# A change to a kernel

A Trainium2 kernel in raw Bass. Each change is traced through the code before it is run; then its result is given, and at the end why.

## The inputs

From the reference program:

~~~python
D_MODEL = 1024
BATCH = 1
SEQ = 512
DEPTH = 1
CHUNK = 64
HEAD_DIM = 64
SWA_Q_HEADS = 8
SWA_KV_HEADS = 2
SWA_WINDOW = 128
WINDOW_CHUNKS = SWA_WINDOW // CHUNK
SWA_BLOCK = 128
FOX_HEADS = 4
SB_HEADS = 4
ATTN_BLOCK = 128
MIX_HEADS = SWA_Q_HEADS + FOX_HEADS + SB_HEADS
MIX_WIDTH = MIX_HEADS * HEAD_DIM
A_Q = SWA_Q_HEADS * HEAD_DIM
A_KV = SWA_KV_HEADS * HEAD_DIM
B_W = FOX_HEADS * HEAD_DIM
C_W = SB_HEADS * HEAD_DIM
IN_SPLITS = (A_Q, A_KV, A_KV, B_W, B_W, B_W, FOX_HEADS, C_W, C_W, C_W)
IN_WIDTH = A_Q + 2 * A_KV + 3 * B_W + FOX_HEADS + 3 * C_W
N_EXPERTS = 32
TOP_K = 4
D_EXPERT = D_MODEL
SWIGLU_LIMIT = 7.0
SWIGLU_ALPHA = 1.702
EXPERT_BLOCK = 256
EPS = 1e-5
kernel_name = "hybrid_chunk_causal_swa_fox_stickbreak_moe"
_drawn_inputs = setup_inputs
def setup_inputs(seed: int = 0) -> dict:
    key = jax.random.key(seed)
    ks = jax.random.split(key, 20)
    nrm = lambda k, shape, s: jax.random.normal(k, shape, jnp.float32) * s
    d = D_MODEL
    return {
        "x": nrm(ks[0], (BATCH, SEQ, d), 1.0),
        "c": nrm(ks[1], (BATCH, d), 1.0),
        "norm1_gain": 1.0 + nrm(ks[2], (DEPTH, d), 0.05),
        "norm2_gain": 1.0 + nrm(ks[3], (DEPTH, d), 0.05),
        "ada_w": nrm(ks[4], (DEPTH, d, 6 * d), 0.5 * d ** -0.5),
        "ada_b": nrm(ks[5], (DEPTH, 6 * d), 0.02),
        "w_in": nrm(ks[6], (DEPTH, d, IN_WIDTH), d ** -0.5),
        "attn_sinks": nrm(ks[7], (DEPTH, SWA_Q_HEADS), 1.0),
        "forget_bias": 1.0 + nrm(ks[8], (DEPTH, FOX_HEADS), 0.5),
        "mix_out_gain": 1.0 + nrm(ks[9], (DEPTH, MIX_WIDTH), 0.05),
        "w_out": nrm(ks[10], (DEPTH, MIX_WIDTH, d), MIX_WIDTH ** -0.5),
        "router_w": nrm(ks[11], (DEPTH, d, N_EXPERTS), d ** -0.5),
        "router_b": nrm(ks[12], (DEPTH, N_EXPERTS), 0.01),
        "expert_w_gate_up": nrm(ks[13], (DEPTH, N_EXPERTS, d, 2 * D_EXPERT), d ** -0.5),
        "expert_b_gate_up": nrm(ks[14], (DEPTH, N_EXPERTS, 2 * D_EXPERT), 0.02),
        "expert_w_down": nrm(ks[15], (DEPTH, N_EXPERTS, D_EXPERT, d), D_EXPERT ** -0.5),
        "expert_b_down": nrm(ks[16], (DEPTH, N_EXPERTS, d), 0.02),
        "final_gain": 1.0 + nrm(ks[17], (d,), 0.05),
    }
def setup_inputs(seed=0):
    import zlib
    import numpy as np
    out = dict(_drawn_inputs(seed))
    spreads = {}
    factors = {'attn_sinks': 64.0,
     'mix_out_gain': 2.738,
     'router_b': 12.698,
     'expert_b_gate_up': 8.0,
     'expert_b_down': 21.518}
    for name, (base, spread) in spreads.items():
        noise = np.random.default_rng([zlib.crc32(name.encode()), seed]).standard_normal(out[name].shape)
        drawn = base * np.exp(spread * noise) if base else spread * noise
        out[name] = __import__('jax').numpy.asarray(drawn.astype(out[name].dtype))
    for name, factor in factors.items():
        out[name] = (out[name] * factor).astype(out[name].dtype)
    return out
~~~

## The kernel

This version passes the check below. Parts that the changes do not touch are left out, as marked.

~~~python
from contextlib import ExitStack
import concourse.bass as bass
from concourse import mybir
F32 = mybir.dt.float32
F32R = mybir.dt.float32r
I32 = mybir.dt.int32
U32 = mybir.dt.uint32
ALU = mybir.AluOpType
ACT = mybir.ActivationFunctionType
AX = mybir.AxisListType
P = 128
SEQ, D = 512, 1024
NT, NK = SEQ // P, D // P
HD = 64
CW = 512
SWA_Q, SWA_KV, FOX, SB = 8, 2, 4, 4
HEADS = SWA_Q + FOX + SB
NE, TOPK = 32, 4
MAX_PASSES = NE + (SEQ * TOPK - NE) // P
NP_TAB = MAX_PASSES + 1
AB = 3
LIMIT, ALPHA, EPS = 7.0, 1.702, 1e-5
NEG = -1e30
QSCALE = HD ** -0.5
SLOTS = 6
# ... lines 26 to 29 left out
UPC = NK // KQ
# ... lines 31 to 35 left out
C_QA, C_KA, C_VA = 0, 512, 640
C_QF, C_KF, C_VF, C_FL = 768, 1024, 1280, 1536
C_QS, C_KS, C_VS = 1540, 1796, 2052
KB = 1024
def build_program(nc, x, c, norm1_gain, norm2_gain, ada_w, ada_b, w_in, attn_sinks, forget_bias,
                  mix_out_gain, w_out, router_w, router_b, w_gu, b_gu, w_dn, b_dn, final_gain, out):
    ctx = ExitStack()
    with ctx:
        base = (nc.sbuf_base + 31) // 32 * 32
        def at(name, shape, dt, offset):
            return nc.alloc_sbuf_tensor_at(name, shape, dt, offset=base + offset)
        ring = at("ring", [P, SLOTS, NK, CW], F32, 0)
# ... lines 48 to 56 left out
        ones = small("ones", [P, P], F32)
# ... lines 58 to 77 left out
        R1, R2, R3, R4 = R0 + 16 * KB, R0 + 32 * KB, R0 + 48 * KB, R0 + 86 * KB
        x_in = at("x_in", [P, NT, D], F32, R0)
        o = at("o", [P, NT, D], F32, R0)
        h2_row = at("h2_row", [P, NT, D], F32, R0)
        mod1 = at("mod1", [P, 2 * D], F32, R1)
# ... lines 83 to 88 stand in the diff
        h2T = at("h2T", [P, NK, SEQ], F32, R2)
        qaT = at("qaT", [P, 4, SEQ], F32, R3)
        kaT = at("kaT", [P, SEQ], F32, R3 + 8 * KB)
        qfT = at("qfT", [P, 2, SEQ], F32, R3 + 10 * KB)
        kfT = at("kfT", [P, 2, SEQ], F32, R3 + 14 * KB)
# ... lines 94 to 97 left out
        vf = at("vf", [P, NT, 4 * HD], F32, R3 + 29 * KB + 512)
        vs = at("vs", [P, NT, 4 * HD], F32, R3 + 33 * KB + 512)
        mod2 = at("mod2", [P, 4 * D], F32, R3)
        resid = at("resid", [P, NT, D], F32, R3 + 16 * KB)
# ... lines 102 to 113 stand in the diff
        causal_add = at("causal_add", [P, P], F32, R4 + 19 * KB)
        tail = R4 + 20 * KB
        flog = at("flog", [P, NT, FOX], F32, tail)
        fwork = at("fwork", [P, NT, FOX], F32, tail + 64)
        fbias = at("fbias", [P, FOX], F32, tail + 128)
        cumf_col = at("cumf_col", [P, NT, FOX], F32, tail + 160)
# ... lines 120 to 123 left out
        lfox = at("lfox", [P, NT, FOX], F32, tail2 + 256)
        mtmp = at("mtmp", [P, 4], F32, tail2 + 320)
        c_col = at("c_col", [P, 4, NK], F32, tail2 + 352)
        assert base + tail + 224 + 640 <= nc.sbuf_usable_end
# ... lines 128 to 134 stand in the diff
        top = at("top", [P, NT, 8], F32, R3 + 33 * KB + 640)
# ... lines 136 to 189 left out
        bank = [ctx.enter_context(nc.psum_tensor(f"bank{i}", [P, 512], F32)) for i in range(8)]
# ... lines 191 to 193 left out
        mod_dram = nc.dram_tensor("mod_row_dram", [1, 4 * D], F32, kind="Internal").ap()
        def sem(name):
            return ctx.enter_context(nc.semaphore(name))
        ring_loaded = [sem(f"ring_loaded{i}") for i in range(SLOTS)]
        (consts, c_in, x_got, gain_got, mod1_bias, small_got, late_got, x_again, bdn_got, bgu_got) = (sem(n) for n in (
            "consts", "c_in", "x_got", "gain_got", "mod1_bias", "small_got", "late_got", "x_again", "bdn_got", "bgu_got"))
        dve_chain, act_chain = sem("dve_chain"), sem("act_chain")
        c_sig, c_ready = sem("c_sig"), sem("c_ready")
        ssq_ready, var_ready, std_ready = sem("ssq_ready"), sem("var_ready"), sem("std_ready")
# ... lines 203 to 212 stand in the diff
        hss_ready, hstd_ready, o_norm, ot_done, ot_read = (sem(n) for n in ("hss_ready", "hstd_ready", "o_norm", "ot_done", "ot_read"))
        mix_done, mix_read, x2_ready = sem("mix_done"), sem("mix_read"), sem("x2_ready")
        h2_ready, h2t_done, h2t_read, h2_stored = (sem(n) for n in ("h2_ready", "h2t_done", "h2t_read", "h2_stored"))
        router_done, gate_z, gate_e, gates_ready, mask_ready, rank_done, tables_ready = (sem(n) for n in (
# ... lines 217 to 242 left out
        win_v = w_in[0].rearrange("(k p) n -> p k n", p=P)
        wout_v = w_out[0].rearrange("(k p) n -> p k n", p=P)
        PROJ = [(0, "T", t * P, qaT[:, t, :], QSCALE) for t in range(4)]
        PROJ += [
# ... lines 247 to 264 stand in the diff
        proj_chunk, ada2_chunk = [], []
# ... lines 266 to 322 stand in the diff
            with sp.Fori(1, n_passes + 1) as p:
                e_now = sp.value_load(etab_i[0:1, bass.ds(p, 1)], min_val=0, max_val=NE - 1)
                e_before = sp.value_load(etab_i[0:1, bass.ds(p - 1, 1)], min_val=0, max_val=NE - 1)
                done = [sp.snap(p * UTURNS + (i + 1 - UTURNS)) for i in range(UTURNS)]
                before = {v: sp.snap(p * 16 + (v - 1) * 16) for v in sorted(set(load0))}
                with sp.If(e_now != e_before):
                    for ch in range(CHUNKS):
                        src = expert_chunk(e_now, ch)
# ... lines 331 to 339 left out
        def _(pool):
# ... lines 341 to 365 left out
            for h in range(4):
                pool.wait_ge(consts, 15 + h)
# ... lines 368 to 373 stand in the diff
                   allow_small_or_imprecise_dtypes=True).then_inc(consts, 1)
            def fetch_tokens():
                g.indirect_dma_start(
                    out=x_rows[:], out_offset=None, in_=h2_dram, in_offset=bass.IndirectOffsetOnAxis(ap=ids[:, 0:1], axis=0),
                    bounds_check=SEQ - 1, oob_is_err=True).then_inc(x_rows_got, 16)
# ... lines 379 to 419 left out
        def _(sc):
            a = nc.scalar
            chain = [0]
            def link(ins):
                chain[0] += 1
                ins.then_inc(act_chain, 1)
                sc.wait_ge(act_chain, chain[0])
# ... lines 427 to 443 left out
            for n in range(NT):
                for half in range(2):
# ... lines 446 to 466 stand in the diff
                cols = SEQ if kind == "swa" else (n + 1) * P
# ... lines 468 to 482 stand in the diff
                    first = HD if n == 0 else 0
                    sc.wait_ge(max_ready, u + 1)
                    for t in range(4):
                        a.activation(soft[:, b, t * P + first:(t + 1) * P], score[:, b, t * P + first:(t + 1) * P],
                                     ACT.Exp, bias=mrow[:, u, t:t + 1], accum_out=lrow[:, n, t:t + 1]).then_inc(exp_ready, 1)
                    a.activation(sinkd[:, n, :], sinkd[:, n, :], ACT.Exp).then_inc(exp_ready, 1)
                elif kind == "fox":
                    sc.wait_ge(max_ready, u + 1)
                    sc.wait_ge(pt_done, u - AB + 1)
                    a.activation(prob[:, b, 0:cols], score[:, b, 0:cols], ACT.Exp, bias=mrow[:, u, 0:1],
                                 accum_out=lfox[:, n, h:h + 1]).then_inc(tri_ready, 1)
                else:
# ... lines 495 to 509 stand in the diff
            sc.wait_ge(pv_done, NU)
            sc.wait_ge(row_stored, 16 * len(ada2_chunk))
            sc.dma_start(mod2[:], mod_dram.broadcast_to([P, 4 * D])).then_inc(late_got, 16)
# ... lines 513 to 623 left out
        def _(ve):
            v = nc.vector
            chain = [0]
            def link(ins):
                chain[0] += 1
                ins.then_inc(dve_chain, 1)
                ve.wait_ge(dve_chain, chain[0])
            def wide(ap, n, m):
                return ap.unsqueeze(2).broadcast_to([P, n, m])
# ... lines 633 to 655 left out
            for n in range(NT):
                if n >= 2:
                    ve.wait_ge(ht_done, 2 * (n - 1))
                link(v.scalar_tensor_tensor(h_row[:, n % 2], x_in[:, n], rstd[:, n:n + 1], mod1[:, D:2 * D], ALU.mult, ALU.mult))
                v.tensor_tensor(h_row[:, n % 2], h_row[:, n % 2], mod1[:, 0:D], ALU.add).then_inc(h_ready, 1)
            link(v.memset(stay_from[:], 1.0))
# ... lines 662 to 670 stand in the diff
                else:
                    ins = v.scalar_tensor_tensor(acc_m, w, c_col[:, 2, k:k + 1], acc_m, ALU.mult, ALU.add)
                    if k == NK - 1:
                        ins.then_inc(acc_ready, 1)
                    else:
                        link(ins)
# ... lines 677 to 715 stand in the diff
                ve.wait_ge(exp_ready, 5 * (u + 1))
                link(v.tensor_tensor(lrow[:, n, :], lrow[:, n, :], sinkd[:, n, :], ALU.add))
                link(v.reciprocal(lrow[:, n, :], lrow[:, n, :]))
                if u >= AB:
                    ve.wait_ge(pt_done, u - AB + 1)
                v.tensor_tensor(prob[:, b].rearrange("p (t j) -> p t j", t=4)[:, :, first:],
                                soft[:, b].rearrange("p (t j) -> p t j", t=4)[:, :, first:],
                                wide(lrow[:, n, :], 4, P - first), ALU.mult).then_inc(swa_ready, 1)
            def fox_outputs(u):
                kind, n, h = ATT[u]
                if kind == "fox" and h == FOX - 1:
# ... lines 727 to 733 stand in the diff
                diag = slice(n * P, (n + 1) * P)
                if kind == "swa":
# ... lines 736 to 742 stand in the diff
                    link(v.scalar_tensor_tensor(mrow[:, u, :], mtmp[:], -1.0, neg_sink[:], ALU.mult, ALU.min))
                    v.tensor_tensor(sinkd[:, n, :], mrow[:, u, :], neg_sink[:], ALU.subtract).then_inc(max_ready, 1)
                elif kind == "fox":
# ... lines 746 to 752 stand in the diff
                    link(v.tensor_reduce(mtmp[:, 0:1], score[:, b, 0:cols], AX.X, ALU.max))
                    v.tensor_scalar(mrow[:, u, 0:1], mtmp[:, 0:1], -1.0, None, ALU.mult).then_inc(max_ready, 1)
                else:
                    ve.wait_ge(sb_read, u - SB0 + 1)
                    v.tensor_tensor(score[:, b, diag], score[:, b, diag], low_strict[:], ALU.mult).then_inc(score_read, 1)
                    link(v.tensor_tensor(soft[:, b, diag], soft[:, b, diag], tri_incl[:, 0:P], ALU.max))
                    link(v.tensor_tensor_scan(stay_from[:, 0:cols][:, ::-1], soft[:, b, 0:cols][:, ::-1],
                                              ones[:, 0:1].broadcast_to([P, cols]), 1.0, ALU.mult, ALU.mult))
# ... lines 761 to 770 stand in the diff
                ve.wait_ge(o_read_v, NT)
# ... lines 772 to 958 left out
        @block.tensor
# ... lines 960 to 968 stand in the diff
            for i in range(4):
# ... lines 970 to 972 left out
            for n in range(NT):
                pe.wait_ge(h_ready, n + 1)
                for half in range(2):
                    if n >= 2:
                        pe.wait_ge(ht_read, 2 * (n - 2) + half + 1)
                    for k in range(4):
                        kk = 4 * half + k
                        mm = t.transpose(bank[2 + 2 * (n % 2) + half][:, k * P:(k + 1) * P], h_row[:, n % 2, kk * P:(kk + 1) * P], ident[:])
                    mm.then_inc(ht_done, 1)
# ... lines 982 to 1033 stand in the diff
                        for a in range(2):
                            half = slice(HD * a, HD * a + HD)
                            first = HD if n == 0 else 0
                            mm = t.matmul(dst[half, tt * P + first:(tt + 1) * P], qaT[half, tt, n * HD:(n + 1) * HD],
                                          kaT[half, k0:(n + 1) * HD], start=True, stop=True)
                else:
                    q, kk = (qfT, kfT) if kind == "fox" else (qsT, ksT)
                    half = slice(HD * (h % 2), HD * (h % 2) + HD)
                    mm = t.matmul(dst[:, 0:(n + 1) * P], q[half, h // 2, n * P:(n + 1) * P], kk[half, h // 2, 0:(n + 1) * P],
                                  start=True, stop=True)
                mm.then_inc(score_done, 1)
            def transpose_probs(u):
                kind, n, h = ATT[u]
                if kind == "swa":
                    pe.wait_ge(swa_ready, u + 1)
                elif kind == "fox":
# ... lines 1050 to 1058 stand in the diff
                else:
                    for m in range(4 if kind == "swa" else n + 1):
                        mm = t.transpose(dst[:, m * P:(m + 1) * P], prob[:, b, m * P:(m + 1) * P], ident[:])
                mm.then_inc(pt_done, 1)
            def times_values(u):
                kind, n, h = ATT[u]
# ... lines 1065 to 1071 stand in the diff
                    vals = va[:, n // 2] if n % 2 else (va[0:HD, 0] if n == 0 else va_mid[:, n // 2 - 1])
                    q0 = (n % 2) * HD
                    for tt in range(4):
                        for a in range(2):
                            head = tt + 4 * a
                            mm = t.matmul(dst[q0:q0 + HD, head * HD:(head + 1) * HD],
# ... lines 1078 to 1094 stand in the diff
                mm.then_inc(pv_done, 1)
# ... lines 1096 to 1106 stand in the diff
            for n in range(NT):
                pe.wait_ge(o_norm, n + 1)
# ... lines 1109 to 1124 left out
            def router(n):
# ... lines 1126 to 1128 left out
                for k in range(NK):
                    mm = t.matmul(bank[0][:, n * NE:(n + 1) * NE], h2T[:, k, n * P:(n + 1) * P], rw[:, k, :],
                                  start=(k == 0), stop=(k == NK - 1))
                if n == NT - 1:
                    mm.then_inc(router_done, 1)
            for n in range(NT):
# ... lines 1135 to 1145 stand in the diff
                h2_transposed(n)
# ... lines 1147 to 1245 left out
def kernel(**inputs):
# ... lines 1247 to 1252 left out
    for name in _INS:
        a = _np.ascontiguousarray(inputs[name])
        arrays[f"in_{name}_dram"] = a
        args.append(nc.dram_tensor(f"in_{name}_dram", a.shape, _mybir.dt.from_np(a.dtype), kind="ExternalInput").ap())
    args.append(nc.dram_tensor("out_0_dram", (1, SEQ, D), _mybir.dt.float32, kind="ExternalOutput").ap())
# ... lines 1258 to 1260 left out
~~~

## The check

Each version is built for the chip and then run in the instruction-level simulator with its race detector on. The run must end, and the outputs must be finite and agree with the reference within bounds. A version can fail by a data race, a semaphore race, a deadlock, NaN or inf, wrong values, a read of memory that it has not written, or a refusal by the build. The simulator fills memory that was never written with NaN and refuses most reads of bytes that still belong to an earlier tile.

## Change 1, to the kernel above

~~~diff
--- before.py
+++ after.py
@@ -83,6 +83,7 @@
         cumf_row = at("cumf_row", [P, FOX, SEQ], F32, R1)
         alibi = at("alibi", [P, 4, P], F32, R1 + 10 * KB)
         c_rep = at("c_rep", [P, NK, P], F32, R1 + 12 * KB)
+        ada_acc = at("ada_acc", [P, 2, CW], F32, R1)
         stay_from = at("stay_from", [P, SEQ + 8], F32, R1 + 12 * KB)
         hT = at("hT", [P, NK, SEQ], F32, R2)
         oT = at("oT", [P, NK, SEQ], F32, R2)
@@ -102,12 +103,13 @@
         head_gain = at("head_gain", [P, NK], F32, R3 + 37 * KB + 512)
         gain = at("gain", [P, D], F32, R4)
         h_row = at("h_row", [P, 2, D], F32, R4 + 4 * KB)
-        ada_acc = at("ada_acc", [P, 2, CW], F32, R4)
         mod_row = at("mod_row", [1, 2, CW], F32, R4 + 12 * KB)
         score = at("score", [P, AB, SEQ], F32, R4)
         soft = at("soft", [P, AB, SEQ], F32, R4 + 6 * KB)
-        prob = at("prob", [P, AB, SEQ], F32, R2)
-        probT = at("probT", [P, AB, SEQ], F32, R2 + 6 * KB)
+        spare = (SLOTS - 1) * NK * CW * 4
+        prob = at("prob", [P, AB, SEQ], F32, spare)
+        probT = at("probT", [P, AB, SEQ], F32, spare + 6 * KB)
+        lfb = at("lfb", [P, 2, NT, P], F32, spare + 12 * KB)
         tri_incl = at("tri_incl", [P, SEQ], F32, R4 + 16 * KB)
         tri_strict = at("tri_strict", [P, P], F32, R4 + 18 * KB)
         low_strict = at("low_strict", [P, P], F32, R4 + 18 * KB + 512)
@@ -128,7 +130,6 @@
         osq = at("osq", [P, D], F32, R4)
         hss = at("hss", [P, NT, HEADS], F32, R4 + 4 * KB)
         gain2 = at("gain2", [P, D], F32, R4 + 12 * KB + 512)
-        lfb = at("lfb", [P, NT, FOX, P], F32, R4 + 4 * KB)
         rw = at("rw", [P, NK, NE], F32, R3 + 32 * KB)
         rb = at("rb", [P, NE], F32, R3 + 33 * KB)
         logit = at("logit", [P, NT, NE], F32, R3 + 33 * KB + 128)
@@ -203,10 +204,10 @@
         ada_done, ada_read = sem("ada_done"), sem("ada_read")
         h_ready, ht_done, ht_read = sem("h_ready"), sem("ht_done"), sem("ht_read")
         proj_done, proj_read = sem("proj_done"), sem("proj_read")
-        fz_ready, fl_ready, lfb_ready, cumf_done, cumf_read = (sem(n) for n in (
-            "fz_ready", "fl_ready", "lfb_ready", "cumf_done", "cumf_read"))
+        fz_ready, fl_ready, lfb_ready = sem("fz_ready"), sem("fl_ready"), sem("lfb_ready")
         score_done, score_read, max_ready, exp_ready, swa_ready, tri_ready, sb_read, stick_ready = (sem(n) for n in (
             "score_done", "score_read", "max_ready", "exp_ready", "swa_ready", "tri_ready", "sb_read", "stick_ready"))
+        lf_ready = sem("lf_ready")
         acc_ready, sum_done, row_ready, row_stored = (sem(n) for n in ("acc_ready", "sum_done", "row_ready", "row_stored"))
         bias_got = [sem(f"bias_got{i}") for i in range(2)]
         pt_done, pt_read, pv_done, o_read_a, o_read_v = (sem(n) for n in ("pt_done", "pt_read", "pv_done", "o_read_a", "o_read_v"))
@@ -247,18 +248,24 @@
             (1, "T", 0, kaT[:], 1.0),
             (1, "V", (P, 2 * P, [0, P, 2 * P, 3 * P]), va[:], 1.0),
             (1, "V", (P, 2 * P, [HD, HD + P, HD + 2 * P]), va_mid[:], 1.0),
-            (1, "T", 256, qfT[:, 0, :], QSCALE),
-            (1, "T", 384, qfT[:, 1, :], QSCALE),
         ]
-        PROJ += [(2, "V", (0, 256 + FOX, [n * P]), (vs[:, n, :], flog[:, n, :]), 1.0) for n in range(NT)]
-        PROJ += [
-            (3, "T", 0, kfT[:, 0, :], 1.0),
-            (3, "T", P, kfT[:, 1, :], 1.0),
-            (3, "V", (256, 512, [0, P]), vf[:, 0:2, :], 1.0),
-            (3, "V", (256, 512, [2 * P, 3 * P]), vf[:, 2:4, :], 1.0),
-        ]
-        PROJ += [(4, "T", j * P, t, s) for j, (t, s) in enumerate((
+        SWA_JOBS = len(PROJ)
+        PROJ += [(1, "V", (256, 512, [2 * n * P, (2 * n + 1) * P]), vs[:, 2 * n:2 * n + 2, :], 1.0) for n in range(NT // 2)]
+        PROJ += [(2, "T", j * P, t, s) for j, (t, s) in enumerate((
             (qsT[:, 0, :], QSCALE), (qsT[:, 1, :], QSCALE), (ksT[:, 0, :], 1.0), (ksT[:, 1, :], 1.0)))]
+        SB_JOBS = len(PROJ)
+        PROJ += [(3, "V", (0, 256 + FOX, [n * P]), (vf[:, n, :], flog[:, n, :]), 1.0) for n in range(NT)]
+        GATE_JOBS = len(PROJ)
+        qk = [(4, "T", j * P, t, s) for j, (t, s) in enumerate((
+            (qfT[:, 0, :], QSCALE), (qfT[:, 1, :], QSCALE), (kfT[:, 0, :], 1.0), (kfT[:, 1, :], 1.0)))]
+        cum = [(None, "cum_col", None, cumf_col[:].rearrange("p n h -> p (n h)"), 1.0)]
+        cum += [(None, "cum_row", h, cumf_row[:, h, :], 1.0) for h in range(FOX)]
+        for k in range(4):
+            PROJ += [qk[k], cum[k]]
+        PROJ += cum[4:]
+        JOBS_OF = {}
+        for j in range(SWA_JOBS, len(PROJ)):
+            JOBS_OF.setdefault(j - SWA_JOBS, []).append(j)
         def ada_chunk(i):
             return [(0, CW, ada_v[:, :, i * CW:(i + 1) * CW])]
         STREAM = [(ada_chunk(i), ada_done, i + 1) for i in range(4)]
@@ -266,57 +273,69 @@
         win_parts = [
             [((2 * t + h) * HD, (2 * t + h + 1) * HD, win_v[:, :, C_QA + (4 * h + t) * HD:C_QA + (4 * h + t + 1) * HD])
              for t in range(4) for h in range(2)],
-            [(0, CW, win_v[:, :, C_KA:C_KA + CW])],
-            [(0, 256, win_v[:, :, C_VS:C_VS + 256]), (256, 256 + FOX, win_v[:, :, C_FL:C_FL + FOX])],
-            [(0, CW, win_v[:, :, C_KF:C_KF + CW])],
+            [(0, 256, win_v[:, :, C_KA:C_KA + 256]), (256, CW, win_v[:, :, C_VS:C_VS + 256])],
             [(0, CW, win_v[:, :, C_QS:C_QS + CW])],
+            [(0, 256, win_v[:, :, C_VF:C_VF + 256]), (256, 256 + FOX, win_v[:, :, C_FL:C_FL + FOX])],
+            [(0, CW, win_v[:, :, C_QF:C_QF + CW])],
         ]
-        for i, parts in enumerate(win_parts):
-            proj_chunk.append(len(STREAM))
-            STREAM.append((parts, proj_done, sum(1 for g in PROJ if g[0] <= i)))
-            for _ in range(1 if i in (0, 4) else 2):
+        for i in ("W0", "W1", "A", "A", "A", "W2", "A", "W3", "A", "A", "W4", "A", "A"):
+            if i == "A":
                 m = len(ada2_chunk)
                 ada2_chunk.append(len(STREAM))
                 STREAM.append((ada_chunk(4 + m), acc_ready, m + 1))
+            else:
+                i = int(i[1])
+                proj_chunk.append(len(STREAM))
+                STREAM.append((win_parts[i], proj_done, max(j + 1 for j, job in enumerate(PROJ) if job[0] == i)))
         OUT0 = len(STREAM)
         STREAM += [([(0, CW, wout_v[:, :, i * CW:(i + 1) * CW])], mix_done, 2 * NT) for i in range(2)]
-        G0 = len(STREAM)
+        RING0 = SLOTS - 1
+        def slot_at(g):
+            return g % RING0
         loads = [0] * SLOTS
         ring_value = []
         for g, (parts, _, _) in enumerate(STREAM):
-            loads[g % SLOTS] += len(parts)
-            ring_value.append(16 * loads[g % SLOTS])
+            loads[slot_at(g)] += len(parts)
+            ring_value.append(16 * loads[slot_at(g)])
+        G0 = len(STREAM)
+        EXPERT_SLOTS = [slot_at(G0), slot_at(G0 + 1), slot_at(G0 + 2), SLOTS - 1, slot_at(G0 + 3), slot_at(G0 + 4)]
+        EXPERT_FREE = [STREAM[G0 - RING0 + i][1:] for i in range(3)] + [None] + [STREAM[G0 - RING0 + i][1:] for i in (3, 4)]
         def slot_of(ch):
-            return (G0 + ch) % SLOTS
+            return EXPERT_SLOTS[ch]
         ADA_STEPS = [(m, k) for m in range(len(ada2_chunk)) for k in range(NK)]
-        PER_JOB = -(-len(ADA_STEPS) // (len(PROJ) - 1))
+        STEPS_TO = [min(min(3 * (j + 1), 24) + 4 * max(0, j - 9), len(ADA_STEPS)) for j in range(len(PROJ))]
         def ada_chunks_over(j):
-            return min((j + 1) * PER_JOB, len(ADA_STEPS)) // NK
+            return STEPS_TO[j] // NK if j >= 0 else 0
         load0 = [loads[slot_of(ch)] + 1 for ch in range(CHUNKS)]
         def expert_chunk(e, ch):
             src, n = (w_gu, ch) if ch < GU_CHUNKS else (w_dn, ch - GU_CHUNKS)
             return src[0, bass.ds(e, 1)].rearrange("a (k p) n -> p (a k) n", p=P)[:, :, n * CW:(n + 1) * CW]
         ATT = [("swa", ch, 0) for ch in range(SEQ // HD)]
+        SB0 = len(ATT)
+        ATT += [("sb", n, h) for n in range(NT) for h in range(SB)]
         FOX0 = len(ATT)
         ATT += [("fox", n, h) for n in range(NT) for h in range(FOX)]
-        SB0 = len(ATT)
-        ATT += [("sb", n, h) for n in range(NT) for h in range(SB)]
         NU = len(ATT)
+        PT2 = SB0 + 10
         N_CONST = 19
         def turns(eng, p):
             return [eng.snap(p * UTURNS + (i + 1)) for i in range(UTURNS + 1)]
+        def pt_bank(u):
+            return bank[2] if u < PT2 else bank[2 + u % 2]
         block = ctx.enter_context(nc.Block())
         @block.sync
         def _(sp):
             for g, (parts, _, _) in enumerate(STREAM):
-                s = g % SLOTS
-                if g >= SLOTS:
-                    sp.wait_ge(STREAM[g - SLOTS][1], STREAM[g - SLOTS][2])
+                s = slot_at(g)
+                if g >= RING0:
+                    sp.wait_ge(STREAM[g - RING0][1], STREAM[g - RING0][2])
                 for a, b, src in parts:
                     sp.dma_start(ring[:, s, :, a:b], src).then_inc(ring_loaded[s], 16)
             for ch in range(CHUNKS):
-                g = G0 + ch - SLOTS
-                sp.wait_ge(STREAM[g][1], STREAM[g][2])
+                if EXPERT_FREE[ch] is None:
+                    sp.wait_ge(pv_done, NU)
+                else:
+                    sp.wait_ge(EXPERT_FREE[ch][0], EXPERT_FREE[ch][1])
                 sp.dma_start(ring[:, slot_of(ch)], expert_chunk(0, ch)).then_inc(ring_loaded[slot_of(ch)], 16)
             sp.wait_ge(tables_ready, 1)
             n_passes = sp.value_load(passes_i[0:1, 0:1], min_val=NE, max_val=MAX_PASSES)
@@ -368,6 +387,17 @@
                 g.iota(expert_of_row[32 * h:32 * h + 32, :], [[0, P]], base=0, channel_multiplier=1,
                        allow_small_or_imprecise_dtypes=True).then_inc(consts, 1)
             pool.wait_ge(consts, N_CONST)
+            for m in range(len(ada2_chunk)):
+                if m >= 2:
+                    pool.wait_ge(row_ready, m - 1)
+                    pool.dma_start(mod_dram[:, (m - 2) * CW:(m - 1) * CW], mod_row[:, m % 2]).then_inc(row_stored, 16)
+                    pool.wait_ge(row_stored, 16 * (m - 1))
+                elif m == 0:
+                    pool.wait_ge(ht_done, 2 * NT)
+                pool.dma_start(mod_row[:, m % 2], ada_b[:, (4 + m) * CW:(5 + m) * CW]).then_inc(bias_got[m % 2], 16)
+            for m in range(len(ada2_chunk) - 2, len(ada2_chunk)):
+                pool.wait_ge(row_ready, m + 1)
+                pool.dma_start(mod_dram[:, m * CW:(m + 1) * CW], mod_row[:, m % 2]).then_inc(row_stored, 16)
             g.iota(iota_e[:], [[1, NE]], base=0, channel_multiplier=0,
                    allow_small_or_imprecise_dtypes=True).then_inc(consts, 1)
             g.iota(iota_p[:], [[1, NP_TAB]], base=0, channel_multiplier=0,
@@ -446,21 +476,11 @@
                     sc.wait_ge(ht_done, 2 * n + half + 1)
                     a.copy(hT[:, 4 * half:4 * half + 4, n * P:(n + 1) * P],
                            bank[2 + 2 * (n % 2) + half][:].rearrange("p (k t) -> p k t", k=4)).then_inc(ht_read, 1)
-            for m in range(len(ada2_chunk)):
-                if m >= 2:
-                    sc.wait_ge(row_ready, m - 1)
-                    sc.dma_start(mod_dram[:, (m - 2) * CW:(m - 1) * CW], mod_row[:, m % 2]).then_inc(row_stored, 16)
-                    sc.wait_ge(row_stored, 16 * (m - 1))
-                elif m == 0:
-                    sc.wait_ge(ht_done, 2 * NT)
-                sc.dma_start(mod_row[:, m % 2], ada_b[:, (4 + m) * CW:(5 + m) * CW]).then_inc(bias_got[m % 2], 16)
-            for m in range(len(ada2_chunk) - 2, len(ada2_chunk)):
-                sc.wait_ge(row_ready, m + 1)
-                sc.dma_start(mod_dram[:, m * CW:(m + 1) * CW], mod_row[:, m % 2]).then_inc(row_stored, 16)
-            sc.wait_ge(fz_ready, 1)
-            link(a.activation(fwork[:], flog[:], ACT.Abs))
-            link(a.activation(fwork[:], fwork[:], ACT.Exp, scale=-1.0))
-            a.activation(fwork[:], fwork[:], ACT.Ln, bias=1.0).then_inc(fl_ready, 1)
+            def softplus():
+                sc.wait_ge(fz_ready, 1)
+                link(a.activation(fwork[:], flog[:], ACT.Abs))
+                link(a.activation(fwork[:], fwork[:], ACT.Exp, scale=-1.0))
+                a.activation(fwork[:], fwork[:], ACT.Ln, bias=1.0).then_inc(fl_ready, 1)
             def transposed(u):
                 kind, n, _ = ATT[u]
                 rows = HD if (kind, n) == ("swa", 0) else P
@@ -468,15 +488,15 @@
                 sc.wait_ge(pt_done, u + 1)
                 if u >= AB:
                     sc.wait_ge(pv_done, u - AB + 1)
-                a.copy(probT[0:rows, u % AB, 0:cols], bank[3 + u % 2][0:rows, 0:cols]).then_inc(pt_read, 1)
+                a.copy(probT[0:rows, u % AB, 0:cols], pt_bank(u)[0:rows, 0:cols]).then_inc(pt_read, 1)
             def outputs(u):
                 kind, n, h = ATT[u]
                 if kind == "swa" and n % 2 == 1:
                     sc.wait_ge(pv_done, u + 1)
-                    a.copy(o[:, n // 2, 0:512], bank[5 + (n // 2) % 2][:]).then_inc(o_read_a, 1)
+                    a.copy(o[:, n // 2, 0:512], bank[4 + (n // 2) % 2][:]).then_inc(o_read_a, 1)
                 if kind == "sb" and h == SB - 1:
                     sc.wait_ge(pv_done, u + 1)
-                    a.copy(o[:, n, 768:1024], bank[7 - n % 2][:, 0:256]).then_inc(o_read_a, 1)
+                    a.copy(o[:, n, 768:1024], bank[4 + n % 2][:, 0:256]).then_inc(o_read_a, 1)
             for u, (kind, n, h) in enumerate(ATT):
                 b, cols = u % AB, (n + 1) * P
                 if kind == "swa":
@@ -495,15 +515,18 @@
                     i = u - SB0
                     sc.wait_ge(score_done, u + 1)
                     if i < AB:
-                        sc.wait_ge(tri_ready, SB0 - FOX0)
+                        sc.wait_ge(exp_ready, 5 * SB0)
+                        sc.wait_ge(swa_ready, u - AB + 1)
                     else:
                         sc.wait_ge(stick_ready, i - AB + 1)
-                    a.activation(soft[:, b, 0:cols], bank[b][:, 0:cols], ACT.Sigmoid, scale=-1.0)
-                    a.activation(score[:, b, 0:cols], bank[b][:, 0:cols], ACT.Sigmoid).then_inc(sb_read, 1)
+                    a.activation(soft[:, b, 0:cols], bank[u % 2][:, 0:cols], ACT.Sigmoid, scale=-1.0)
+                    a.activation(score[:, b, 0:cols], bank[u % 2][:, 0:cols], ACT.Sigmoid).then_inc(sb_read, 1)
                 if u >= 1:
                     transposed(u - 1)
                 if u >= 3:
                     outputs(u - 3)
+                if u == GATE_JOBS - SWA_JOBS:
+                    softplus()
             transposed(NU - 1)
             for u in range(NU - 3, NU):
                 outputs(u)
@@ -662,9 +685,9 @@
             ve.wait_ge(ht_done, 2 * NT)
             def ada_step(m, k):
                 g, acc_m = ada2_chunk[m], ada_acc[:, m % 2]
-                w = ring[:, g % SLOTS, k, :]
+                w = ring[:, slot_at(g), k, :]
                 if k == 0:
-                    ve.wait_ge(ring_loaded[g % SLOTS], ring_value[g])
+                    ve.wait_ge(ring_loaded[slot_at(g)], ring_value[g])
                     if m >= 2:
                         ve.wait_ge(sum_done, m - 1)
                     link(v.tensor_scalar(acc_m, w, c_col[:, 2, 0:1], None, ALU.mult))
@@ -677,39 +700,44 @@
             def ada_row(m):
                 ve.wait_ge(sum_done, m + 1)
                 ve.wait_ge(bias_got[m % 2], 16 * (m // 2 + 1))
-                v.tensor_tensor(mod_row[:, m % 2], bank[2 + m % 2][0:1, :], mod_row[:, m % 2], ALU.add).then_inc(row_ready, 1)
-            for j, (i, kind, cols, dst, scale) in enumerate(PROJ):
+                v.tensor_tensor(mod_row[:, m % 2], bank[3][0:1, :], mod_row[:, m % 2], ALU.add).then_inc(row_ready, 1)
+            def project(j):
+                i, kind, cols, dst, scale = PROJ[j]
+                src = bank[6 + j % 2]
+                if kind == "cum_col":
+                    ve.wait_ge(fl_ready, 1)
+                    v.scalar_tensor_tensor(flog[:], flog[:], 0.0, fwork[:], ALU.min, ALU.subtract).then_inc(lf_ready, 1)
+                    ve.wait_ge(lf_ready, 1)
+                    for h in range(2):
+                        repeat_head(h)
                 ve.wait_ge(proj_done, j + 1)
-                src = bank[6 + j % 2]
-                if kind != "V":
+                if kind == "cum_row":
+                    v.tensor_copy(dst, src[:]).then_inc(proj_read, 1)
+                    if cols + 2 < FOX:
+                        repeat_head(cols + 2)
+                elif kind == "cum_col":
+                    v.tensor_copy(dst, src[:, 0:NT * FOX]).then_inc(proj_read, 1)
+                elif kind == "T":
                     v.tensor_scalar(dst, src[:], scale, None, ALU.mult).then_inc(proj_read, 1)
-                elif i == 2:
+                elif i == 3:
                     link(v.tensor_copy(dst[1], src[:, 256:256 + FOX]))
                     v.tensor_copy(dst[0], src[:, 0:256]).then_inc(proj_read, 1)
                 else:
                     w = cols[1] - cols[0]
                     m = len(cols[2])
                     v.tensor_copy(dst, src[:, 0:m * w].rearrange("p (m w) -> p m w", m=m)).then_inc(proj_read, 1)
-                if (i, kind) == (2, "V") and cols[2] == [3 * P]:
+                if j == GATE_JOBS - 1:
                     ve.wait_ge(proj_read, j + 1)
                     v.tensor_tensor(flog[:], flog[:], fbias[:].unsqueeze(1).broadcast_to([P, NT, FOX]), ALU.add).then_inc(fz_ready, 1)
-                if j >= 2:
-                    for m in range(ada_chunks_over(j - 3), ada_chunks_over(j - 2)):
-                        ada_row(m)
-                for m, k in ADA_STEPS[PER_JOB * j:PER_JOB * (j + 1)]:
+                for m in range(ada_chunks_over(j - 3), ada_chunks_over(j - 2)):
+                    ada_row(m)
+                for m, k in ADA_STEPS[STEPS_TO[j - 1] if j else 0:STEPS_TO[j]]:
                     ada_step(m, k)
-            for m in range(ada_chunks_over(len(PROJ) - 3), len(ada2_chunk)):
-                ada_row(m)
-            ve.wait_ge(fl_ready, 1)
-            link(v.scalar_tensor_tensor(flog[:], flog[:], 0.0, fwork[:], ALU.min, ALU.subtract))
-            v.tensor_copy(lfb[:].rearrange("p n h m -> p (n h) m"),
-                          wide(flog[:].rearrange("p n h -> p (n h)"), NT * FOX, P)).then_inc(lfb_ready, 1)
-            ve.wait_ge(cumf_done, 1)
-            v.tensor_copy(cumf_col[:].rearrange("p n h -> p (n h)"), bank[4][:, 0:NT * FOX]).then_inc(cumf_read, 1)
-            for h in range(FOX):
-                ve.wait_ge(cumf_done, h + 2)
-                v.tensor_copy(cumf_row[:, h, :], bank[(5, 0, 1, 2)[h]][:]).then_inc(cumf_read, 1)
-            ve.wait_ge(cumf_read, 1 + FOX)
+            def repeat_head(h):
+                v.tensor_copy(lfb[:, h % 2], wide(flog[:, :, h], NT, P)).then_inc(lfb_ready, 1)
+            for j in range(SWA_JOBS):
+                project(j)
+            ve.wait_ge(proj_read, SWA_JOBS)
             def swa_normalize(u):
                 n, b = ATT[u][1], u % AB
                 first = HD if n == 0 else 0
@@ -727,7 +755,7 @@
                     ve.wait_ge(pv_done, u + 1)
                     link(v.reciprocal(lfox[:, n, :], lfox[:, n, :]))
                     v.tensor_tensor(o[:, n, 512:768].rearrange("p (h d) -> p h d", h=FOX),
-                                    bank[7 - n % 2][:, 0:256].rearrange("p (h d) -> p h d", h=FOX),
+                                    bank[4 + n % 2][:, 0:256].rearrange("p (h d) -> p h d", h=FOX),
                                     wide(lfox[:, n, :], FOX, HD), ALU.mult).then_inc(o_read_v, 1)
             for u, (kind, n, h) in enumerate(ATT):
                 b, cols = u % AB, (n + 1) * P
@@ -736,7 +764,7 @@
                     first = HD if n == 0 else 0
                     s4 = score[:, b].rearrange("p (t j) -> p t j", t=4)[:, :, first:]
                     ve.wait_ge(score_done, u + 1)
-                    v.tensor_tensor(s4, bank[b][:].rearrange("p (t j) -> p t j", t=4)[:, :, first:],
+                    v.tensor_tensor(s4, bank[u % 2][:].rearrange("p (t j) -> p t j", t=4)[:, :, first:],
                                     alibi[:, :, first:], ALU.add).then_inc(score_read, 1)
                     ve.wait_ge(score_read, u + 1)
                     link(v.tensor_reduce(mtmp[:], s4, AX.X, ALU.max))
@@ -746,7 +774,9 @@
                     ve.wait_ge(score_done, u + 1)
                     if u >= FOX0 + AB:
                         ve.wait_ge(tri_ready, u - AB + 1 - FOX0)
-                    v.scalar_tensor_tensor(score[:, b, 0:cols], bank[b][:, 0:cols], cumf_col[:, n, h:h + 1],
+                    else:
+                        ve.wait_ge(stick_ready, u - AB + 1 - SB0)
+                    v.scalar_tensor_tensor(score[:, b, 0:cols], bank[u % 2][:, 0:cols], cumf_col[:, n, h:h + 1],
                                            cumf_row[:, h, 0:cols], ALU.add, ALU.subtract).then_inc(score_read, 1)
                     ve.wait_ge(score_read, u + 1)
                     link(v.tensor_tensor(score[:, b, diag], score[:, b, diag], causal_add[:], ALU.add))
@@ -761,10 +791,16 @@
                     ve.wait_ge(score_read, u + 1)
                     ve.wait_ge(pt_done, u - AB + 1)
                     v.tensor_tensor(prob[:, b, 0:cols], score[:, b, 0:cols], stay_from[:, 1:cols + 1], ALU.mult).then_inc(stick_ready, 1)
-                if u >= 1 and ATT[u - 1][0] == "swa":
-                    swa_normalize(u - 1)
+                if kind == "swa":
+                    swa_normalize(u)
+                for j in JOBS_OF.get(u - 1, ()):
+                    project(j)
+                if u == FOX0 - 1:
+                    ve.wait_ge(proj_read, len(PROJ))
                 if u >= 3:
                     fox_outputs(u - 3)
+            for u in range(NU - 3, NU):
+                fox_outputs(u)
             ve.wait_ge(pv_done, NU)
             for n in range(NT):
                 ve.wait_ge(o_read_a, NT + n + 1)
@@ -960,9 +996,9 @@
         def _(pe):
             t = nc.tensor
             def ada(g, i):
-                pe.wait_ge(ring_loaded[g % SLOTS], ring_value[g])
+                pe.wait_ge(ring_loaded[slot_at(g)], ring_value[g])
                 for k in range(NK):
-                    mm = t.matmul(bank[i % 2][:], c_rep[:, k, :], ring[:, g % SLOTS, k, :], start=(k == 0), stop=(k == NK - 1))
+                    mm = t.matmul(bank[i % 2][:], c_rep[:, k, :], ring[:, slot_at(g), k, :], start=(k == 0), stop=(k == NK - 1))
                 mm.then_inc(ada_done, 1)
             pe.wait_ge(consts, N_CONST)
             pe.wait_ge(c_ready, 1)
@@ -982,52 +1018,53 @@
             pe.wait_ge(ht_read, 2 * NT)
             def ada_sum(m):
                 pe.wait_ge(acc_ready, m + 1)
-                if m >= 2:
-                    pe.wait_ge(row_ready, m - 1)
-                t.matmul(bank[2 + m % 2][0:1, :], ones[:, 0:1], ada_acc[:, m % 2], start=True, stop=True).then_inc(sum_done, 1)
-            for j, (i, kind, cols, dst, scale) in enumerate(PROJ):
-                g = proj_chunk[i]
-                pe.wait_ge(ring_loaded[g % SLOTS], ring_value[g])
+                if m >= 1:
+                    pe.wait_ge(row_ready, m)
+                t.matmul(bank[3][0:1, :], ones[:, 0:1], ada_acc[:, m % 2], start=True, stop=True).then_inc(sum_done, 1)
+            def project(j):
+                i, kind, cols, dst, scale = PROJ[j]
                 if j >= 2:
                     pe.wait_ge(proj_read, j - 1)
-                w, dstb = ring[:, g % SLOTS], bank[6 + j % 2]
-                if kind == "V":
-                    c0, c1, tokens = cols
-                    for m, t0 in enumerate(tokens):
+                dstb = bank[6 + j % 2]
+                if kind == "cum_col":
+                    pe.wait_ge(lf_ready, 1)
+                    for n in range(NT):
+                        for m in range(n + 1):
+                            mm = t.matmul(dstb[:, n * FOX:(n + 1) * FOX], ones[:] if m < n else tri_incl[:, 0:P], flog[:, m, :],
+                                          start=(m == 0), stop=(m == n))
+                elif kind == "cum_row":
+                    pe.wait_ge(lfb_ready, cols + 1)
+                    for m in range(NT):
+                        mm = t.matmul(dstb[:, m * P:SEQ], lfb[:, cols % 2, m, :], tri_incl[:, 0:SEQ - m * P],
+                                      start=(m == 0), stop=(m == NT - 1))
+                else:
+                    g = proj_chunk[i]
+                    pe.wait_ge(ring_loaded[slot_at(g)], ring_value[g])
+                    w = ring[:, slot_at(g)]
+                    if kind == "V":
+                        c0, c1, tokens = cols
+                        for m, t0 in enumerate(tokens):
+                            for k in range(NK):
+                                mm = t.matmul(dstb[:, m * (c1 - c0):(m + 1) * (c1 - c0)], hT[:, k, t0:t0 + P], w[:, k, c0:c1],
+                                              start=(k == 0), stop=(k == NK - 1))
+                    else:
                         for k in range(NK):
-                            mm = t.matmul(dstb[:, m * (c1 - c0):(m + 1) * (c1 - c0)], hT[:, k, t0:t0 + P], w[:, k, c0:c1],
-                                          start=(k == 0), stop=(k == NK - 1))
-                else:
-                    for k in range(NK):
-                        mm = t.matmul(dstb[:], w[:, k, cols:cols + P], hT[:, k, :], start=(k == 0), stop=(k == NK - 1))
+                            mm = t.matmul(dstb[:], w[:, k, cols:cols + P], hT[:, k, :], start=(k == 0), stop=(k == NK - 1))
                 mm.then_inc(proj_done, 1)
-                if j >= 1:
-                    for m in range(ada_chunks_over(j - 2), ada_chunks_over(j - 1)):
-                        ada_sum(m)
-            for m in range(ada_chunks_over(len(PROJ) - 2), len(ada2_chunk)):
-                ada_sum(m)
-            pe.wait_ge(lfb_ready, 1)
-            for n in range(NT):
-                for j in range(n + 1):
-                    mm = t.matmul(bank[4][:, n * FOX:(n + 1) * FOX], ones[:] if j < n else tri_incl[:, 0:P], flog[:, j, :],
-                                  start=(j == 0), stop=(j == n))
-            mm.then_inc(cumf_done, 1)
-            for h in range(FOX):
-                for j in range(NT):
-                    mm = t.matmul(bank[(5, 0, 1, 2)[h]][:, j * P:SEQ], lfb[:, j, h, :], tri_incl[:, 0:SEQ - j * P],
-                                  start=(j == 0), stop=(j == NT - 1))
-                mm.then_inc(cumf_done, 1)
-            pe.wait_ge(cumf_read, 1 + FOX)
-            pe.wait_ge(proj_read, len(PROJ))
-            pe.wait_ge(row_ready, len(ada2_chunk))
+                for m in range(ada_chunks_over(j - 2), ada_chunks_over(j - 1)):
+                    ada_sum(m)
+            for j in range(SWA_JOBS):
+                project(j)
             def scores(u):
                 kind, n, h = ATT[u]
-                if u >= AB:
-                    if ATT[u - AB][0] == "sb":
-                        pe.wait_ge(sb_read, u - AB - SB0 + 1)
+                if u >= 2:
+                    if ATT[u - 2][0] == "sb":
+                        pe.wait_ge(sb_read, u - 2 - SB0 + 1)
                     else:
-                        pe.wait_ge(score_read, u - AB + 1)
-                dst = bank[u % AB]
+                        pe.wait_ge(score_read, u - 2 + 1)
+                if u in (0, SB0, FOX0):
+                    pe.wait_ge(proj_read, {0: SWA_JOBS, SB0: SB_JOBS, FOX0: len(PROJ)}[u])
+                dst = bank[u % 2]
                 if kind == "swa":
                     k0 = 0 if n == 0 else (n - 1) * HD
                     for tt in range(4):
@@ -1050,9 +1087,13 @@
                     pe.wait_ge(tri_ready, u - FOX0 + 1)
                 else:
                     pe.wait_ge(stick_ready, u - SB0 + 1)
-                if u >= 2:
+                if 1 <= u <= PT2:
+                    pe.wait_ge(pt_read, u)
+                elif u >= 2:
                     pe.wait_ge(pt_read, u - 1)
-                dst, b = bank[3 + u % 2], u % AB
+                if u == PT2:
+                    pe.wait_ge(row_ready, len(ada2_chunk))
+                dst, b = pt_bank(u), u % AB
                 if kind == "swa" and n == 0:
                     for tt in range(4):
                         mm = t.transpose(dst[0:HD, tt * P:(tt + 1) * P], prob[:, b, tt * P + HD:(tt + 1) * P], ident[:])
@@ -1065,7 +1106,7 @@
                 b = u % AB
                 pe.wait_ge(pt_read, u + 1)
                 if kind == "swa":
-                    dst = bank[5 + (n // 2) % 2]
+                    dst = bank[4 + (n // 2) % 2]
                     if n % 2 == 0 and n >= 4:
                         pe.wait_ge(o_read_a, n // 2 - 1)
                     rows = HD if n == 0 else P
@@ -1078,17 +1119,15 @@
                                           probT[0:rows, b, tt * P + a * HD:tt * P + (a + 1) * HD],
                                           vals[0:rows, a * HD:(a + 1) * HD], start=True, stop=True)
                 else:
-                    dst = bank[7 - n % 2]
+                    dst = bank[4 + n % 2]
                     vals = vf if kind == "fox" else vs
-                    if h == 0 and kind == "fox" and n == 1:
-                        pe.wait_ge(o_read_a, NT)
-                    if h == 0 and kind == "fox" and n >= 2:
-                        pe.wait_ge(o_read_v, n - 1)
-                    if h == 0 and kind == "sb":
-                        if n < 2:
-                            pe.wait_ge(o_read_v, n + 3)
+                    if h == 0:
+                        if kind == "sb":
+                            pe.wait_ge(o_read_a, 3 + n if n < 2 else NT + n - 1)
+                        elif n < 2:
+                            pe.wait_ge(o_read_a, NT + 3 + n)
                         else:
-                            pe.wait_ge(o_read_a, NT + n - 1)
+                            pe.wait_ge(o_read_v, n - 1)
                     for m in range(n + 1):
                         mm = t.matmul(dst[:, h * HD:(h + 1) * HD], probT[:, b, m * P:(m + 1) * P], vals[:, m, h * HD:(h + 1) * HD],
                                       start=(m == 0), stop=(m == n))
@@ -1096,11 +1135,13 @@
             scores(0)
             scores(1)
             for u in range(NU):
+                transpose_probs(u)
                 if u + 2 < NU:
                     scores(u + 2)
-                transpose_probs(u)
                 if u >= 1:
                     times_values(u - 1)
+                for j in JOBS_OF.get(u, ()):
+                    project(j)
             times_values(NU - 1)
             pe.wait_ge(sb_read, SB * NT)
             pe.wait_ge(pt_read, NU)
@@ -1135,11 +1176,11 @@
                 pe.wait_ge(ot_read, 2 * n + 2 if n < NT - 1 else 2 * NT)
                 for half in range(2):
                     g, i = OUT0 + half, 2 * n + half
-                    pe.wait_ge(ring_loaded[g % SLOTS], ring_value[g])
+                    pe.wait_ge(ring_loaded[slot_at(g)], ring_value[g])
                     if i >= 4:
                         pe.wait_ge(mix_read, i - 3)
                     for k in range(NK):
-                        mm = t.matmul(bank[i % 4][:], oT[:, k, n * P:(n + 1) * P], ring[:, g % SLOTS, k, :],
+                        mm = t.matmul(bank[i % 4][:], oT[:, k, n * P:(n + 1) * P], ring[:, slot_at(g), k, :],
                                       start=(k == 0), stop=(k == NK - 1))
                     mm.then_inc(mix_done, 1)
             for n in range(NT):
~~~

### Trace

1. Hunks in order.
- Hunk 1 moves `ada_acc` from R4 to R1.
- Hunk 2 moves `prob` and `probT`, and adds a smaller `lfb`, into ring slot 5 (`spare`). Hunk 3 drops the old `lfb`.
- Hunk 4 removes `cumf_done` and `cumf_read` and adds `lf_ready`.
- Hunk 5 reorders PROJ, turns the cumulative sums into jobs, and adds JOBS_OF.
- Hunk 6 streams through 5 slots, sets EXPERT_SLOTS, STEPS_TO, `pt_bank`, and puts "sb" before "fox" in ATT.
- Hunk 7 moves the `mod_row` DMAs to the Pool queue.
- Hunks 8 to 10 (ACT): `softplus` moves into the loop, PV banks become 4/5, score banks 0/1, and the sb waits change.
- The DVE hunks add `project`, `repeat_head`, the fox `stick_ready` wait and `swa_normalize(u)`.
- The PE hunks do the same for `project`, `ada_sum` into bank 3, `scores`, `transpose_probs` and `times_values`.

2. Job numbers. SWA jobs are 0 to 6, `vs` 7 and 8, so SWA_JOBS = 7. The sb q/k jobs are 9 to 12 (SB_JOBS = 13) and the gate jobs 13 to 16 (GATE_JOBS = 17). Then qk0 = 17, cum_col = 18, qk1 = 19, row0 = 20, qk2 = 21, row1 = 22, qk3 = 23, row2 = 24, row3 = 25. PE runs job j at unit j-7, and DVE runs it one unit later. SB0 = 8, FOX0 = 24, NU = 40, PT2 = 18.

3. Does `ada_acc` at R1 collide with `cumf_row`? `ada_acc[:, 0]` is R1 to R1+2 KB, which is also `cumf_row` head 0. STEPS_TO[17] = 24+32 = 56 ends chunk 6, and STEPS_TO[19] = 64 ends chunk 7. DVE runs `ada_row(6)` in job 19, with `ve.wait_ge(sum_done, m + 1)` = 7, before job 20 writes head 0. `ada_row(7)` is in job 21, before job 22 writes head 1. `mod1`, at the same address, was read before `ve.wait_ge(ht_done, 2 * NT)`. Closed.

4. Is slot 5 free and large enough? `spare` = 5·8·512·4 = 81920 bytes. The three tensors take 6+6+4 = 16 KB, one slot exactly. STREAM uses slots g % 5, so only expert chunk 3 enters slot 5, after `sp.wait_ge(pv_done, NU)`. That follows the last PE read of `probT`, and earlier PE reads of `prob` and `lfb`, since matmuls complete in program order. Closed.

5. Can the stream stall? STREAM: 0-3 ada, 4 W0, 5 W1, 6-8 A0-A2, 9 W2, 10 A3, 11 W3, 12-13 A4-A5, 14 W4, 15-16 A6-A7, 17-18 out; G0 = 19.
- A3 (g = 10) waits `proj_done` 9, and DVE first needs it in job 10.
- W3 waits `acc_ready` 1 (job 2).
- W4 waits `proj_done` 13, and job 17 needs it.
- A7 waits `proj_done` 17, and job 18 needs it.
Each wait is met by an earlier job. Closed.

6. `ada_sum` and bank 3. `ada_sum(m)` waits `row_ready` m. For m = 7 (after job 20) it needs `row_ready` 7, given by `ada_row(6)` in job 19. `transpose_probs(18)` waits `row_ready` 8 (DVE unit 15) before bank 3 joins `pt_bank`. Up to u = 18, `pe.wait_ge(pt_read, u)` protects the single bank 2. Closed.

7. The gate chain. DVE job 16 at unit 10 raises `fz_ready`. ACT runs `softplus()` at u = 10, after its own sb activations for u = 10, which DVE needs first. PE job 18 (end of unit 11) waits `lf_ready`, raised by DVE at unit 12. That unit needs `score_done` 13 (scores(12) at PE unit 10) through ACT, and `pt_done` 10. No cycle. `repeat_head` gives `lfb_ready` 2, and later copies follow `proj_done` of the row that read the same half. Closed.

8. Score banks. `scores(u)` waits the read of u-2: `sb_read` u-9 for sb, otherwise `score_read` u-1. The sb branch also raises `score_read` (`low_strict[:], ALU.mult).then_inc(score_read, 1)`), so that counter stays u+1 across kinds. PV banks: sb n = 0 waits `o_read_a` 3, n = 2 waits 5; fox n = 0 waits 7. These match the last users of banks 4 and 5.

9. Which other semaphores count by u across all kinds? The reordering puts 16 sb units before fox, so each counter needs recounting. `tri_ready` is taken relative to FOX0 and `stick_ready` to SB0, so both survive. `exp_ready` and `swa_ready` count only swa units, which still come first. `pt_done`, `pt_read` and `pv_done` are raised by every unit. `max_ready` remains.

10. `max_ready` is raised in the swa branch, `ALU.subtract).then_inc(max_ready, 1)`, and in the fox branch, `None, ALU.mult).then_inc(max_ready, 1)`. The sb branch raises `score_read` and then `stick_ready`; its printed lines run from `ve.wait_ge(sb_read, u - SB0 + 1)` to the `prob` multiply, with no `max_ready`.

11. Who waits? ACT's fox branch, in printed lines outside every hunk: `sc.wait_ge(max_ready, u + 1)`. In the old order, fox units were 8 to 23 and followed swa directly, so u+1 matched the count. Now the first fox unit is u = 24, and the wait is for 25.

12. By hand: after swa, `max_ready` = 8; after sb, 8. DVE at u = 24 takes `stick_ready` 14 (long met), and raises 9. If scores arrive, u = 25 gives 10 and u = 26 gives 11. At u = 27 it waits `tri_ready` 1, from `u - AB + 1 - FOX0`. Only ACT's fox exp raises `tri_ready`, and ACT is stopped at `max_ready` 25. Could later work release it? All 16 fox units would bring the total to only 24, and DVE cannot leave the loop first.

13. The rest of the machine stops with it. PE's `transpose_probs(24)` waits `tri_ready` 1. ACT never runs the transposed copy of unit 23 either, because that comes after the blocked activation in iteration 24. `pv_done` never reaches 40, and SP's slot-5 load waits for that.

14. Could another fault come first? In sb, ACT's first three units wait `exp_ready` 40 and `swa_ready` 6, 7, 8, covering `score` and `soft` reuse; later ones wait `stick_ready`. `stay_from` keeps 1.0 at index cols, since sb still goes by rising n. The Pool queue orders `mod_row` loads and stores with `row_ready` and `row_stored`. The new instructions use ordinary SBUF and PSUM operands on engines that may access them. No earlier fault appears in the printed lines.

15. The forecast is a hang at the first fox unit, certain on any schedule: ACT waits for `max_ready` 25 while DVE stalls with it at 11 or less. The reordering of ATT left that absolute count behind.

Verdict before the run: it deadlocks (chance of passing: 3 in 100).

### Result

The version deadlocked.

~~~text
DeadlockException: Deadlock detected!
simulate(): machine quiescent with 5 timeline(s) still parked — deadlock:
  Core 0: PE waits for ACT, ACT waits for DVE, DVE waits for PE.
  The program has branches, so an instruction said to be still to come may never run.
  Core 0: PE is stuck at I-3127 (EventSemaphore, just before kernel.py:1102): tri_ready (Sem138) is 0 and must be >= 1. ACT I-788 (Activation, kernel.py:512) would add 1, but comes 2 instructions after I-787, where ACT is stuck; 15 more instructions would add to it.
  Core 0: ACT is stuck at I-787 (EventSemaphore, just before kernel.py:512): max_ready (Sem135) is 10 and must be >= 25. DVE I-1744 (TensorScalarPtr, kernel.py:784) would add 1, but comes 4 instructions after I-1737, where DVE is stuck; 13 more instructions would add to it.
  Core 0: DVE is stuck at I-1737 (EventSemaphore, just before kernel.py:779): score_done (Sem133) is 26 and must be >= 27. PE I-3130 (Matmult, kernel.py:1079) would add 1, but comes 2 instructions after I-3127, where PE is stuck; 13 more instructions would add to it.
  Core 0: SP is stuck at I-218 (DMACopy, kernel.py:339): pv_done (Sem150) is 23 and must be >= 40. PE I-3135 (Matmult, kernel.py:1132) would add 1, but comes 6 instructions after I-3127, where PE is stuck; 16 more instructions would add to it.
  Core 0: PL is stuck at I-411 (EventSemaphore, just before kernel.py:406): h2_stored (Sem164) is 0 and must be >= 64. ACT I-912 (DMACopy, kernel.py:548) would add 16, but comes 87 instructions after I-787, where ACT is stuck; 3 more instructions would add to it.
~~~

## Trying a fix

Steps 10 to 12 found this. ACT's fox branch parks at `max_ready` 25 with 10: eight swa units plus fox units 24 and 25. PE then lacks `tri_ready` 1, and DVE lacks `score_done` 27. The wait must exclude the 16 sb units, which raise nothing.

~~~diff
--- before.py
+++ after.py
@@ -508,5 +508,5 @@
                     a.activation(sinkd[:, n, :], sinkd[:, n, :], ACT.Exp).then_inc(exp_ready, 1)
                 elif kind == "fox":
-                    sc.wait_ge(max_ready, u + 1)
+                    sc.wait_ge(max_ready, u + 1 - (FOX0 - SB0))
                     sc.wait_ge(pt_done, u - AB + 1)
                     a.activation(prob[:, b, 0:cols], score[:, b, 0:cols], ACT.Exp, bias=mrow[:, u, 0:1],
~~~

Fox unit 24 now waits for 9 and unit 39 for 24, exactly the count after DVE's own increment for that unit, so `mrow` is ready and the cycle opens. The swa wait stays right. No space changes. The risk lies after the attention loop: `vf` is now read last, and left-out loads over it could rest on an older count. The printed waits there use `pv_done` NU, which favours a pass. Chance of passing: 76 in 100.

The patched version passed the check.

The pass confirms that the count for fox units now agrees with the raises, though in the simulator only, as the patched version was not run on a chip. It cures the fault, adds no order and gives up nothing of the change. No other place needs mending in the printed lines. The cause's "which raise nothing" is false: sb units raise `score_read` and `stick_ready`, among others; what they do not raise is `max_ready`. The forecast's "The printed waits there use `pv_done` NU" is too wide: PE waits there for `sb_read` and `pt_read`, and DVE also for `o_read_a` and `o_read_v`. The loads over `vf` that the forecast feared stand in left-out lines, so only the pass speaks for them.

## Why change 1 failed

A wait for a count taken from the unit index can be met only if the raises that do not themselves depend on the wait reach that count. Here `u + 1` asks for one raise from every unit up to u. The rule comes from the code's counts. Before the change fox followed swa directly, so u + 1 equalled the raises, and that protected the line. A chip would hang too (not run): the Trainium skill's page on debugging hangs names unsatisfiable semaphore waits as a cause.

The trace in hindsight. Steps 10 and 11 decided it. Step 12 is false where it says "At u = 27 it waits `tri_ready` 1": DVE stops at u = 26 on `score_done`, because PE issues `scores(26)` only after the blocked `transpose_probs(24)`. The conditional 11 is therefore not reached; its ceiling of 24 is right. The run confirms step 13's PE and SP stops. That the patched version passes supports steps 3 to 8, on ring, bank and job order, in the simulator only. Step 14 speaks for printed lines only.

To carry over. When a loop's unit order is changed, recount each wait whose count is computed from the unit index, absolute or relative to a start, against the units that really raise its semaphore, including waits in lines outside the diff.
